# A change to a kernel

A Trainium2 kernel in Tile. Each change is traced through the code before it is run; then its result is given, and at the end why.

## The inputs

From the reference program:

~~~python
D_MODEL = 1024
BATCH = 1
SEQ = 1024
DEPTH = 1
DEC_BATCH = 1
DEC_SEQ = 32
PAST_LEN = 512
CHUNK = 64
Q_BLOCK = 128
PLE_DIM = 256
EPS = 1e-6
A_HEADS = D_MODEL // 128
A_DIM = 64
A_VDIM = 2 * A_DIM
R_HEADS = D_MODEL // 128
R_DK = 64
R_DV = 128
ROPE_BASE = 10000.0
D_FF = -(-8 * D_MODEL // (3 * 256)) * 256
IN_WIDTHS = (
    A_HEADS * 2 * A_DIM,
    A_HEADS * 2 * A_DIM,
    A_HEADS * A_VDIM,
    R_HEADS * R_DK,
    R_HEADS * R_DK,
    R_HEADS * R_DV,
    R_HEADS * R_DV,
    D_MODEL,
    D_MODEL,
)
IN_WIDTH = sum(IN_WIDTHS)
kernel_name = "diffattn_retention_gated_stream_step"
_drawn_inputs = setup_inputs
def setup_inputs(seed: int = 0) -> dict:
    key = jax.random.key(seed)
    ks = jax.random.split(key, 24)
    f32 = jnp.float32
    def nrm(k, shape, s):
        return jax.random.normal(k, shape, f32) * s
    def gain(k, shape):
        return 1.0 + 0.02 * jax.random.normal(k, shape, f32)
    return {
        "x_prompt": nrm(ks[0], (BATCH, SEQ, D_MODEL), 1.0),
        "x_sample": nrm(ks[1], (DEC_BATCH, DEC_SEQ, D_MODEL), 1.0),
        "cache_attn_k": nrm(ks[2], (DEPTH, DEC_BATCH, PAST_LEN, A_HEADS, 2 * A_DIM), 1.0),
        "cache_attn_v": nrm(ks[3], (DEPTH, DEC_BATCH, PAST_LEN, A_HEADS, A_VDIM), 1.0),
        "state_ret": nrm(ks[4], (DEPTH, DEC_BATCH, R_HEADS, R_DK, R_DV), 0.5),
        "p_prompt": nrm(ks[5], (DEPTH, BATCH, SEQ, PLE_DIM), 1.0),
        "p_sample": nrm(ks[6], (DEPTH, DEC_BATCH, DEC_SEQ, PLE_DIM), 1.0),
        "w_in": nrm(ks[7], (DEPTH, D_MODEL, IN_WIDTH), D_MODEL ** -0.5),
        "g_mix_norm": gain(ks[8], (DEPTH, D_MODEL)),
        "g_q_norm": gain(ks[9], (DEPTH, A_DIM)),
        "g_k_norm": gain(ks[10], (DEPTH, A_DIM)),
        "lam_q": nrm(ks[11], (DEPTH, 2, A_DIM), 0.1),
        "lam_k": nrm(ks[12], (DEPTH, 2, A_DIM), 0.1),
        "g_sub_norm": gain(ks[13], (DEPTH, A_VDIM)),
        "g_ret_norm": gain(ks[14], (DEPTH, R_HEADS, R_DV)),
        "w_o": nrm(ks[15], (DEPTH, D_MODEL, D_MODEL), D_MODEL ** -0.5),
        "g_ffn_norm": gain(ks[16], (DEPTH, D_MODEL)),
        "w_ff_gate": nrm(ks[17], (DEPTH, D_MODEL, D_FF), D_MODEL ** -0.5),
        "w_ff_up": nrm(ks[18], (DEPTH, D_MODEL, D_FF), D_MODEL ** -0.5),
        "w_ff_down": nrm(ks[19], (DEPTH, D_FF, D_MODEL), D_FF ** -0.5),
        "g_ple_norm": gain(ks[20], (DEPTH, D_MODEL)),
        "w_ple": nrm(ks[21], (DEPTH, PLE_DIM, D_MODEL), PLE_DIM ** -0.5),
        "w_ple_gate": nrm(ks[22], (DEPTH, D_MODEL, D_MODEL), D_MODEL ** -0.5),
    }
def setup_inputs(seed=0):
    import zlib
    import numpy as np
    out = dict(_drawn_inputs(seed))
    spreads = {}
    factors = {'g_q_norm': 6.523,
     'lam_k': 8.0,
     'g_sub_norm': 6.88,
     'g_ret_norm': 8.0,
     'g_ffn_norm': 4.478,
     'g_ple_norm': 8.0}
    for name, (base, spread) in spreads.items():
        noise = np.random.default_rng([zlib.crc32(name.encode()), seed]).standard_normal(out[name].shape)
        drawn = base * np.exp(spread * noise) if base else spread * noise
        out[name] = __import__('jax').numpy.asarray(drawn.astype(out[name].dtype))
    for name, factor in factors.items():
        out[name] = (out[name] * factor).astype(out[name].dtype)
    return out
~~~

## The kernel

This version passes the check below. Parts that the changes do not touch are left out, as marked.

~~~python
import math
from contextlib import ExitStack
import numpy as np
import concourse.bass as bass
import concourse.bass_isa as bass_isa
import concourse.tile as tile
from concourse import mybir
from concourse._compat import with_exitstack
F32 = mybir.dt.float32
F16 = mybir.dt.float16
BF16 = mybir.dt.bfloat16
I32 = mybir.dt.int32
# ... lines 13 to 17 left out
P = 128
D = 1024
KD = D // P
T = 1056
TP = 1024
TS = 32
NT = 9
H = 8
# ... lines 26 to 28 left out
CH = 352
NCH = 3
NW = 4
WIDTH = (352, 352, 176, 176)
# ... lines 33 to 36 left out
NEG = -3.0e38
# ... lines 38 to 52 stand in the diff
def DM(mb):
    return {"D": mb * 2.9}
def X(us):
    return {"D": us}
def xbar(tiles):
    return 1.15 + 0.006 * tiles
def landed(tiles):
    return ("delay", 1.3 + 0.02 * tiles)
def either(*ds):
    out = {}
    for d in ds:
# ... lines 64 to 71 stand in the diff
        self.ready, self.n, self.now = [], 0, 0.0
    def add(self, gen, prio=0, at=None):
        self.n += 1
        self._step([gen, prio, self.n, self.now if at is None else at, None, False], None)
    def _step(self, c, value):
        while True:
# ... lines 78 to 83 left out
            if isinstance(spec, dict):
                if c[5] and "M" not in spec:
                    c[3] += LAT
                elif "M" in spec and not c[5]:
                    c[3] += MARGIN
# ... lines 89 to 91 left out
            kind, key = spec
            if kind == "get":
                pool = self.buffers[key]
                if not pool:
                    self.waiting[key].append(c)
# ... lines 97 to 100 left out
            elif kind == "put":
                if self.waiting[key]:
                    w = self.waiting[key].pop(0)
# ... lines 104 to 107 left out
                else:
                    self.buffers[key].append(c[3])
            elif kind == "later":
                self.add(iter_later(*key), c[1], c[3])
            elif kind == "set":
                self.events[key] = c[3]
                t = c[3]
                for w in self.sleepers.pop(key, []):
# ... lines 116 to 118 left out
            elif kind == "prio":
                c[1] = key
            elif kind == "delay":
                c[3] += key
            elif kind == "wait":
                if key not in self.events:
                    self.sleepers.setdefault(key, []).append(c)
                    return
                c[3] = max(c[3], self.events[key])
    def run(self):
        while self.ready:
            best = None
# ... lines 131 to 142 stand in the diff
def iter_later(key, us):
    yield ("delay", us)
    yield ("put", key)
def drain(gen):
    spec = next(gen, None)
    while spec is not None:
        try:
            spec = gen.send(next(iter(spec)) if isinstance(spec, dict) else None)
# ... lines 151 to 153 left out
def kernel_body(
# ... lines 155 to 166 left out
    ckT: bass.AP,
    cv: bass.AP,
# ... lines 169 to 179 left out
):
    nc = tc.nc
    DT = tc.tile_pool
# ... lines 183 to 187 left out
    mix_d = dram.tile([H, P, 2, T], F16, name="mix_d")
# ... lines 189 to 191 left out
    def p2of(out, src, n, tag, norm=False):
        c = sm(n, tag + "c")
        yield V(n)
        nc.vector.tensor_scalar(out=c, in0=src, scalar1=1e-6 if tag == "gn" else 1e-36 if norm else 1e-18,
# ... lines 196 to 213 left out
    mixun = const.tile([P, H], F32, name="mixun")
# ... lines 215 to 221 left out
    def spread_max(amax, n, tag, at_bank=None):
        if at_bank is None:
            yield ("wait", "id")
        key, pool = at_bank or ("o", ps_o)
        yield ("get", key)
# ... lines 227 to 233 stand in the diff
            row = mc[0:1]
# ... lines 235 to 241 left out
    def weight_scale(amax, n, gi, tag, pool=True, norm=False, total=False, at_bank=None):
        p2 = sm(n, tag + "p2", 3)
        if total:
            if at_bank is None:
                yield ("wait", "id")
            key, psum = at_bank or ("o", ps_o)
            yield ("get", key)
            yield M(0.06)
            ps = psum.tile([P, 512], F32, tag=key, name="mt")[:, 0:1]
            nc.tensor.matmul(out=ps, lhsT=ones16, rhs=amax, start=True, stop=True)
            yield ("delay", 0.3 if at_bank else 0.0)
            yield from p2of(p2, ps, n, tag, norm)
            yield ("put", key)
        elif pool:
            yield G(0, 0.1)
# ... lines 257 to 287 left out
    def norm_steps(acc, dg, tag, split, late=0, W=CH):
# ... lines 289 to 315 left out
    def square_sum(pool, xf, k0, k1, acc, W=CH):
        for k in range(k0, k1):
            sq = acc if k == 0 else pool.tile([P, W], F32, tag="sq", name="sq")
            nc.scalar.activation(sq, xf(k), AF.Square)
# ... lines 320 to 325 stand in the diff
    def load_block_steps(src, w, b, gi, tag, rowf, out, tail=False, due=None, late=None, hold=None):
        yield ("get", "st")
        st = stage()[:, 0:KD * 256].rearrange("p (k c) -> p k c", k=KD)
        if due == 0:
            if b:
                yield ("wait", "wl0")
            for q in range(4):
                yield DM(0.25)
                nc.sync.dma_start(out=st[:, 2 * q:2 * q + 2], in_=src[:, 2 * q:2 * q + 2])
            yield ("set", "wl%d" % b)
        else:
            yield DM(1.0)
            nc.sync.dma_start(out=st, in_=src)
            yield ("delay", 3.0)
        norm = rowf is None and not tail
        am4 = sm(4, "wam4", 3)
        am8 = sm(8, "wam8%d" % b, 1) if rowf is not None else None
        for q in range(4):
# ... lines 344 to 346 left out
            if norm:
                if q % 2:
                    yield S(1024, 0.24)
# ... lines 350 to 356 stand in the diff
                nc.vector.tensor_reduce(out=am8[:, 2 * q:2 * q + 2], in_=sq, axis=AX.X, op=ALU.max, apply_absolute_value=True)
# ... lines 358 to 364 left out
        else:
            nc.vector.tensor_reduce(out=am, in_=am4 if rowf is None else am8, axis=AX.X, op=ALU.max)
        s, d = yield from weight_scale(am, 1, gi, tag + str(b), tail, norm, norm)
# ... lines 368 to 412 left out
    with ExitStack() as pa:
# ... lines 414 to 499 left out
        def const_b():
            yield ("wait", ("n", 0))
            yield ("get", "th")
            yield ("get", "z")
            rows_sb = wk.tile([P, 3, P], F32, tag="th", name="th").rearrange("p a c -> p (a c)")
# ... lines 505 to 509 left out
            yield ("delay", 2.0)
# ... lines 511 to 516 left out
            nc.vector.tensor_reduce(out=gam, in_=rows_sb[:, 0:256].rearrange("p (a c) -> p a c", a=2),
                                    axis=AX.X, op=ALU.max, apply_absolute_value=True)
# ... lines 519 to 533 left out
            yield V(2)
# ... lines 535 to 546 stand in the diff
            nc.scalar.activation(le, ls, AF.Exp)
# ... lines 548 to 568 left out
            yield ("put", "th")
            yield ("put", "z")
            yield ("set", "const")
        def norm_x(i):
# ... lines 573 to 582 left out
            yield ("get", "xc")
# ... lines 584 to 586 left out
            yield ("delay", 3.0)
# ... lines 588 to 601 left out
            if i == 0:
                yield ("set", ("n", 0))
            if i == 0:
                yield ("wait", "id")
            for b in range(2):
# ... lines 607 to 611 left out
                if b:
                    yield ("put", "xc")
                    xdone.append(i)
                    if len(xdone) == NT:
# ... lines 616 to 624 stand in the diff
        def project(w, ps, i, s):
            t0 = i * P
            if i < NT - 1:
                for k in range(KD):
# ... lines 629 to 632 left out
                    xhi = xh[:, k, 0, t0:t0 + P]
                    nc.tensor.matmul(out=ps, lhsT=xhi, rhs=w[:, k, 0], start=(k == 0), stop=False)
                    nc.tensor.matmul(out=ps, lhsT=xhi, rhs=w[:, k, 1], start=False, stop=False)
                    nc.tensor.matmul(out=ps, lhsT=xh[:, k, 1, t0:t0 + P], rhs=w[:, k, 0], start=False, stop=(k == KD - 1))
# ... lines 637 to 646 left out
        def fold(i, ps):
            if i < NT - 1:
                return ps, "pj"
            yield ("get", "su")
            yield S(P)
# ... lines 652 to 658 stand in the diff
                nc.tensor.transpose(out=ps[:, g * P:g * P + P], in_=suz[:, g], identity=id32)
# ... lines 660 to 666 stand in the diff
            return r
        def prep_head_a(h, w, e):
# ... lines 669 to 671 left out
            if h > 1:
# ... lines 673 to 680 stand in the diff
            nc.vector.tensor_scalar(out=do_p, in0=dA[1], scalar1=lun, scalar2=_f(2.0 ** 20), op0=ALU.mult, op1=ALU.mult)
# ... lines 682 to 684 left out
            yield ("set", ("pa", h))
        def cache_steps(h, dA, e):
# ... lines 687 to 697 stand in the diff
            sq = pp_.tile([P, 1024], F32, tag="p", name="csq").bitcast(BF16)
            for m, (n, src) in enumerate(((1024, st[:, 0:1024]), (512, st[:, 1024:1536]))):
                yield ("prio", 2 if due - at[0] > FAR else -2)
                yield S(n, 0.24)
                nc.scalar.activation(sq[:, 0:n], src, AF.Square, accum_out=am[:, m:m + 1])
            yield ("put", "p")
            yield ("get", "o")
            yield M(0.06)
# ... lines 706 to 712 stand in the diff
            nc.vector.scalar_tensor_tensor(out=ar[:, 1:2], in0=dv, scalar=dv, in1=pt[:, 1:2], op0=ALU.mult, op1=ALU.max)
# ... lines 714 to 737 left out
            for m in range(2):
                yield ("prio", 2 if due - at[0] > FAR else -2)
                yield S(512, 0.08)
                nc.scalar.activation(kcs[:, m], kc[:, m], AF.Copy, scale=s[:, 0:1])
                yield V(512, 1.0, 0.06)
                nc.vector.scalar_tensor_tensor(out=kcs[:, 2 + m], in0=kc[:, m], scalar=s[:, 0:1], in1=kcs[:, m],
                                               op0=ALU.mult, op1=ALU.subtract)
            yield S(512, 0.08)
            nc.scalar.activation(vcs[:, :, 0], vc, AF.Copy, scale=s[:, 1:2])
            yield V(512, 1.0, 0.06)
            nc.vector.scalar_tensor_tensor(out=vcs[:, :, 1], in0=vc, scalar=s[:, 1:2], in1=vcs[:, :, 0],
# ... lines 749 to 751 left out
            yield ("set", ("cache", h))
        def attend(key, i, R, q4, sblocks, masked, vblocks, NK, sc_ap, do_ap):
# ... lines 754 to 756 left out
            for ms in ((0, 1),) if NK <= 512 else ((0,), (1,)):
                yield ("get", "sc")
                yield M(len(ms) * (2 * NK / 2400.0 + 0.03))
                ps = ps_s.tile([P, 1024], F32, tag="sc", name="sc")
                for m in ms:
                    for b0, n, kts in sblocks:
                        o = ps[0:R, 512 * ms.index(m) + b0:512 * ms.index(m) + b0 + n]
                        nc.tensor.matmul(out=o, lhsT=q4[:, m, 0:R], rhs=kts[:, m], start=True, stop=False)
                        if masked and b0 + n == NK:
                            nc.tensor.matmul(out=o[:, n - 64:n], lhsT=mrow[:, 0:R], rhs=mneg, start=False, stop=False)
                        nc.tensor.matmul(out=o, lhsT=q4[:, m, 0:R], rhs=kts[:, 2 + m], start=False, stop=True)
# ... lines 768 to 774 stand in the diff
                g = yield either(V(1, 1.0, 0.06), G(1, 0.2))
                ENG[g].tensor_scalar(out=nb[0:R, mc], in0=nm[0:R, mc], scalar1=sc_ap[0:R], scalar2=None, op0=ALU.mult)
                for m in ms:
                    yield ("get", "p")
                    yield S(NK, 0.14)
                    pt = pp_.tile([P, 1024], F32, tag="p", name="p")
                    if NK % P and not m:
                        nc.gpsimd.memset(pt[:, NK:NK + P - NK % P], 0.0)
                    p0 = 512 * ms.index(m)
                    nc.scalar.activation(pt[0:R, 0:NK], ps[0:R, p0:p0 + NK], AF.Exp, bias=nb[0:R, m:m + 1], scale=sc_ap[0:R],
# ... lines 785 to 794 left out
            p0, p1 = pm[0][0:R, 0:NK], pm[1][0:R, 0:NK]
            yield V(NK, 1.0, 0.06)
# ... lines 797 to 801 left out
            NB = nb_ * P
            pf = pm[1].bitcast(F16)
            hi, lo, src = pf[0:R, 0:NB], pf[0:R, NB:2 * NB], pm[0][0:R, 0:NB]
            g = yield either(S(NB, 0.05), V(NB, 1.0, 0.06))
            if g == "S":
                nc.scalar.activation(hi, src, AF.Copy, scale=lsc[0:R])
            else:
                nc.vector.tensor_scalar(out=hi, in0=src, scalar1=lsc[0:R], scalar2=None, op0=ALU.mult)
# ... lines 810 to 847 left out
        def rotary(h, i, R, zr):
# ... lines 849 to 851 left out
            yield G(128)
# ... lines 853 to 855 left out
            yield G(128)
# ... lines 857 to 859 left out
            yield G(64)
            nc.gpsimd.tensor_tensor(out=qkv[0:R, :, 0], in0=ta[0:R, :, 0], in1=tb[0:R, :, 1], op=ALU.subtract)
            yield G(64)
            nc.gpsimd.tensor_tensor(out=qkv[0:R, :, 1], in0=ta[0:R, :, 1], in1=tb[0:R, :, 0], op=ALU.add)
        def values(h, i, R, ps, kv, zr, dA, e, buf, key):
            yield ("prio", -1)
            t0 = i * P
            yield S(P, 0.05)
            nc.scalar.activation(kv[0:R, 1], ps[0:R, 256:384], AF.Copy, scale=dA[1][0:R])
# ... lines 869 to 873 left out
            for b in range(2):
# ... lines 875 to 881 stand in the diff
            yield ("prio", 1)
            yield ("set", ("v",) + key)
            yield from rotary(h, i, R, zr)
            yield ("put", "rot")
            yield ("set", ("rot", h, i))
        def unit_a(h, i, ps, dA, e):
            R, RT = P, P if i < NT - 1 else TS
            t0 = i * P
# ... lines 890 to 898 left out
            yield ("get", "kv")
            kv = wk.tile([P, 2, P], F32, tag="kv", name="kv", bufs=3)
            if h * NT + i >= NQ:
                yield ("wait", ("ret",) + divmod(h * NT + i - NQ, NT))
            yield ("get", "rot")
            zr = wk.tile([P, P], F32, tag="zr", name="zr")
            flow.add(values(h, i, R, ps, kv, zr, dA, e, buf, (h, i)), 1)
            yield ("prio", 0)
            zg = z.rearrange("p a (b c) -> p (a b) c", b=2)
            yield ("get", "sqz")
# ... lines 909 to 915 stand in the diff
            r = yield from rms_small(ss, R, 4, "qk")
            g = yield either(G(256), V(256))
            ENG[g].tensor_tensor(out=zg[0:R], in0=zg[0:R], in1=r[0:R].unsqueeze(2).broadcast_to([R, 4, 64]), op=ALU.mult)
            g = yield either(G(256), V(256))
            ENG[g].tensor_tensor(out=z[0:R], in0=z[0:R], in1=gqk[0:R], op=ALU.mult)
# ... lines 921 to 928 stand in the diff
            yield ("get", "qst")
# ... lines 930 to 945 left out
            yield X(xbar(2 * R // 16))
            nc.sync.dma_start_transpose(out=q4[:, :, 0:R], in_=rows[:, 0:256])
            yield X(xbar(4 * RT // 16))
            nc.sync.dma_start_transpose(out=kT[:, :, t0:t0 + RT], in_=rows[0:RT, 256:768])
            yield landed(4 * RT // 16)
            yield ("put", "qst")
            if i < NT - 1:
                if i:
                    yield ("wait", ("k", h, i - 1))
                yield ("set", ("k", h, i))
                NK = t0 + P
                sblocks = [(b0, min(512, NK - b0), kT[:, :, b0:min(b0 + 512, NK)]) for b0 in range(0, NK, 512)]
                yield from attend((h, i), i, R, q4, sblocks, True, [(P, vh[:, j, 0], vh[:, j, 1]) for j in range(i + 1)],
                                  NK, scs, e["do_p"])
            else:
                sblocks = [(0, PAST, e["kcs"]), (PAST, TS, kT[:, :, t0:t0 + TS])]
# ... lines 962 to 965 left out
            yield ("set", ("oa", h, i))
        def prep_head_b(h, w, e):
# ... lines 968 to 970 left out
            if h > 1:
# ... lines 972 to 978 stand in the diff
            bd = sm(1, "bd")
# ... lines 980 to 997 left out
            yield ("set", ("pb", h))
            if h + 1 == H:
                yield ("set", "mixun")
        def retention(h, i, R, vr, e, box):
            yield ("wait", ("rot", h, i))
            yield ("get", "o")
            yield M(0.11)
# ... lines 1005 to 1013 stand in the diff
                yield ("wait", ("S",) + divmod(h * NT + i - 1, NT))
# ... lines 1015 to 1019 left out
# ... lines 1020 to 1026 stand in the diff
            nc.tensor.matmul(out=por, lhsT=inn[0:R, 0:R], rhs=vr[0:R], start=(S_in is None), stop=True)
# ... lines 1028 to 1034 stand in the diff
                nc.vector.tensor_scalar(out=Sq, in0=pr[0:64, 384:512], scalar1=gT, scalar2=None, op0=ALU.mult)
            else:
                nc.vector.tensor_tensor(out=Sq, in0=S_in[0:64], in1=pr[0:64, 384:512], op=ALU.add)
                yield V(128, 0.5)
                nc.vector.tensor_scalar(out=Sq, in0=Sq, scalar1=gT, scalar2=None, op0=ALU.mult)
            yield ("put", "o")
# ... lines 1041 to 1047 stand in the diff
            yield ("wait", ("pb", h))
# ... lines 1049 to 1051 left out
            yield ("get", "ret")
# ... lines 1053 to 1055 left out
            yield ("get", "th")
            yield S(P, 0.05)
            th = wk.tile([P, 3, P], F32, tag="th", name="th")
            nc.scalar.activation(th[0:R, 0], ps[0:R, 128:256], AF.Tanh, scale=hdB[0:R, 0:1])
# ... lines 1060 to 1066 stand in the diff
            yield ("put", buf)
# ... lines 1068 to 1070 left out
            yield ("put", "ret")
            por = box[0]
            yield S(P, 0.0)
            sq = wk.tile([P, P], F32, tag="sqj", name="sqj", bufs=1)
# ... lines 1075 to 1081 stand in the diff
            g = yield either(G(P), V(P))
            ENG[g].tensor_tensor(out=of[0:R], in0=gu[0:R], in1=of[0:R], op=ALU.mult)
            yield V(P)
            nc.vector.scalar_tensor_tensor(out=of[0:R], in0=th[0:R, 2], scalar=1.0, in1=of[0:R], op0=ALU.add, op1=ALU.mult)
# ... lines 1086 to 1088 left out
            nc.vector.scalar_tensor_tensor(out=mx[0:R], in0=th[0:R, 1], scalar=1.0, in1=oa[0:R, (h * NT + i) % NQ], op0=ALU.add, op1=ALU.mult)
            yield ("set", ("mx", h, i))
            yield ("put", "th")
            g = yield either(G(P), V(P))
            ENG[g].tensor_tensor(out=mx[0:R], in0=mx[0:R], in1=of[0:R], op=ALU.add)
            yield ("get", "ms")
            yield S(P, 0.05)
            ms = wk.tile([P, 2, P], F16, tag="ms", name="ms")
            nc.scalar.activation(ms[:, 0], mx, AF.Copy, scale=smx)
            yield V(P, 1.0, 0.06)
            nc.vector.scalar_tensor_tensor(out=ms[:, 1], in0=mx, scalar=smx, in1=ms[:, 0], op0=ALU.mult, op1=ALU.subtract)
            yield ("get", "mix")
            mt = hp.tile([P, 2, P], F16, tag="mixT", name="mixT", bufs=4)
            yield X(xbar(2 * RT // 16))
# ... lines 1103 to 1111 stand in the diff
            def steps(b0, b1):
                if b0 == 0:
                    yield ("get", "w")
                    res.extend(pair_tile())
                    yield ("set", ("wt", ab, h))
                yield ("wait", ("wt", ab, h))
                for b in range(b0, b1):
                    yield from load_block_steps(win[h, 2 * ab + b], res[0], b, 0, "wAB"[1 + ab], None, res[1],
                                                due=h * NT + ab * (LAG if h else 9))
                    yield ("set", ("w", ab, h, b))
# ... lines 1122 to 1126 left out
        tail = dict(wos=[None, None])
        def load_wo_0():
# ... lines 1129 to 1131 left out
            tail["wos"][0] = w, d
            for j in range(2):
                yield from load_block_steps(wo[j], w, j, None, "o", mixun, d)
            yield ("set", "wo0")
        def load_wo_1(j):
            yield ("wait", "wo0")
            yield ("wait", "ple")
            def late():
                if j == 0:
                    yield ("get", "w")
                    tail["wos"][1] = pair_tile()
                    yield ("set", "wo1")
                yield ("wait", "wo1")
                tail["wos"][1][1][j] = d[j]
                return tail["wos"][1][0]
            d = [None, None]
            if j:
                tail["hold"] = {}
            yield from load_block_steps(wo[2 + j], None, j, None, "o", mixun, d, late=late, hold=tail["hold"] if j else None)
        def load_ple():
# ... lines 1152 to 1154 left out
            for n, (src, c, o) in enumerate(((pT, T, 0), (wple, D, 4 * T))):
# ... lines 1156 to 1159 left out
                nc.sync.dma_start(out=st, in_=src)
                yield ("delay", 2.0)
# ... lines 1162 to 1170 stand in the diff
                for k, cs in cuts:
# ... lines 1172 to 1182 left out
            tail["ple"] = parts + [d]
            yield ("set", "ple")
        def ple(part):
            yield ("wait", "ple")
            pp16, wp16, pd = tail["ple"]
            for m in (2 * part,):
                for pair in (((m, 0), (m, 1)), ((m + 1, 0), (m + 1, 1)), ((m, 2), (m + 1, 2))):
                    for n, (j, c) in enumerate(pair):
                        yield ("get", "pj")
                        yield M(0.89)
                        pp = ps_j.tile([P, 512], F32, tag="pj", name="pj")[:, 0:CH]
                        js, cs = slice(j * P, (j + 1) * P), slice(c * CH, (c + 1) * CH)
                        for k in range(2):
# ... lines 1196 to 1202 stand in the diff
                            nc.scalar.activation(pws[:, n], pp, AF.Copy, scale=pd)
# ... lines 1204 to 1207 left out
                    if c < 2:
                        nc.sync.dma_start(out=pw_d[j, :, 0:2 * CH], in_=pws.rearrange("p a t -> p (a t)"))
                    else:
                        nc.sync.dma_start(out=pw_d[m:m + 2, :, 2 * CH:3 * CH].rearrange("m p t -> p m t"), in_=pws)
                    yield ("later", ("p", 2.2))
        def last_mix():
            for i in range(NT):
                yield ("wait", ("b", H - 1, i))
            nc.sync.dma_start(out=tail["mixs"][:, H - 1], in_=mix_d[H - 1])
        def stream():
            env, wAs, wBs = {}, {0: []}, {}
            flow.add(const_a(), 0)
            flow.add(const_c(), 0)
# ... lines 1221 to 1226 left out
            for s in range(NT * H + LAG):
                at[0] = s
                h, i = divmod(s, NT)
                if h < H:
# ... lines 1231 to 1244 left out
                    if i == 4 and h + 1 < H:
# ... lines 1246 to 1249 left out
                    if i == 4 and h + 1 == H:
# ... lines 1251 to 1260 left out
                    yield ("set", ("pA", s + 1))
# ... lines 1262 to 1264 left out
                if s >= LAG:
# ... lines 1266 to 1271 left out
                    ps = ps_j.tile([P, 512], F32, tag="pj", name="pj")
                    yield from project(wBs[h][0], ps, i, s)
                    if (h, i) == (H - 1, NT - 1):
                        tail["mixs"] = xh_pool.tile([P, KD, 2, T], F16, tag="xh", name="mixs")
                        for j in range(H - 1):
                            nc.sync.dma_start(out=tail["mixs"][:, j], in_=mix_d[j])
                        flow.add(last_mix(), 0)
                    flow.add(unit_b(h, i, ps, wBs[h][1], env[h]), 0)
                    if i == NT - 1:
                        yield ("put", "w")
# ... lines 1282 to 1288 stand in the diff
            flow.add(stream(), 3)
# ... lines 1290 to 1292 left out
    def bank():
        return psb.tile([P, 512], F32, tag="ps", name="ps")[:, 0:CH]
# ... lines 1295 to 1298 left out
    with ExitStack() as pc:
# ... lines 1300 to 1304 left out
        def down_mm(ps, wt, js, c, first=True, last=True):
            cs = slice(c * CH, (c + 1) * CH)
# ... lines 1307 to 1313 left out
        with ExitStack() as pw:
# ... lines 1315 to 1318 left out
            xc = pb.enter_context(DT(name="xcB", bufs=4))
            wos = tail["wos"]
            mixs = xh1 = tail["mixs"]
# ... lines 1322 to 1329 left out
            ROWS = (1, 2)
            def parts16(key, out, src):
                p, name, k = key
                n, CW = ROWS[p], WIDTH[2 * p]
# ... lines 1334 to 1338 left out
            def sums(c, k):
                p, CW = c // 2, WIDTH[c]
# ... lines 1341 to 1359 left out
                else:
                    for j in range(n):
                        yield ("wait", ("o", 0, "t2", k + j))
                    t2 = xfs[0][:, lo, 0:CW]
# ... lines 1364 to 1372 left out
            def residual(c):
                p, odd = divmod(c, 2)
                CW = WIDTH[c]
                cs = span(c)
                xf = xc.tile([P, KD, CW], F32, tag="xf%d" % p, name="xf", bufs=2)
# ... lines 1378 to 1380 left out
                n = ROWS[p]
# ... lines 1382 to 1388 stand in the diff
                    nc.sync.dma_start(out=x1_d[m, :, cs], in_=xf[:, m])
# ... lines 1390 to 1393 left out
                    yield S(n * CW, 0.05)
                    sq = wkb.tile([P, CH], F32, tag="sq", name="sq")[:, 0:n * CW] if m >= n else acc
                    nc.scalar.activation(sq.rearrange("p (a c) -> p a c", a=n), xf[:, m + 1 - n:m + 1], AF.Square)
                    if m >= n:
                        yield V(n * CW)
# ... lines 1399 to 1401 left out
                yield ("delay", 2.0 if c + 1 < NW else 0.5)
                yield M(0.3)
                B = CW // 4
                ps = pss.tile([P, 512], F32, tag="ss", name="ss")
                for b in range(4):
# ... lines 1407 to 1416 stand in the diff
                dg = wkb.tile([P, CH], F32, tag="dg", name="dg")[:, 0:CW]
# ... lines 1418 to 1420 left out
                yield ("delay", 2.0 if c + 1 < NW else 0.5)
                yield M(0.5)
# ... lines 1423 to 1429 stand in the diff
                    if k % n:
# ... lines 1431 to 1437 left out
            def split(j, w, s, i, src):
                yield S(HK * P, 0.18)
                nc.scalar.activation(w[:, i, 0], src, AF.Copy, scale=s)
                yield ("delay", 0.4)
                yield V(HK * P, 1.0, 0.06)
                nc.vector.scalar_tensor_tensor(out=w[:, i, 1], in0=src, scalar=s, in1=w[:, i, 0], op0=ALU.mult, op1=ALU.subtract)
                yield ("set", ("gw", j, i))
            def comb_w(out, in0, in1, op):
                yield G(HK * P, 0.1)
                nc.gpsimd.tensor_tensor(out=out, in0=in0, in1=in1, op=op)
                yield ("delay", 0.6)
            def load_gu(j):
# ... lines 1450 to 1453 left out
                yield ("delay", 2.0)
                yield ("get", "w")
                yield ("delay", 0.6)
# ... lines 1457 to 1493 left out
            def load_dn(m):
# ... lines 1495 to 1529 left out
                yield ("set", ("dn", m))
            def gu_out(key, j, cs, pg, pu):
                hd, CW = gus[j][1], WIDTH[2 * key[1]]
                yield ("get", "th")
                yield S(CW, 0.15)
                th = tp.tile([P, CH], F32, tag="th", name="th", bufs=2)[:, 0:CW]
                nc.scalar.activation(th, pg, AF.Tanh, scale=hd)
                yield V(CW)
                nc.vector.scalar_tensor_tensor(out=th, in0=th, scalar=1.0, in1=pg, op0=ALU.add, op1=ALU.mult)
                yield V(CW)
                nc.vector.scalar_tensor_tensor(out=th, in0=th, scalar=_f(2.0 ** -28), in1=pu, op0=ALU.mult, op1=ALU.mult)
                hi = a_row(j)[:, 0, cs]
                yield S(CW, 0.05)
                nc.scalar.activation(hi, th, AF.Copy, scale=_f(2.0 ** -11))
                yield V(CW)
                nc.vector.scalar_tensor_tensor(out=a_row(j)[:, 1, cs], in0=hi, scalar=-2048.0, in1=th,
                                               op0=ALU.mult, op1=ALU.add)
                yield ("put", "th")
                yield ("set", ("go",) + key)
            def gu_sums(j, p):
                ca, cb = span(2 * p), span(2 * p + 1)
                CW = WIDTH[2 * p]
                def sn(tag):
                    return tp.tile([P, CH], F32, tag=tag, name=tag, bufs=2)[:, 0:CW]
                def product(n):
                    yield ("wait", ("pp", j, p, n))
# ... lines 1556 to 1562 stand in the diff
                    ps = yield from product(n)
                    yield S(CW, 0.03)
# ... lines 1565 to 1572 left out
                yield V(CW)
# ... lines 1574 to 1617 left out
            def stream_bc():
# ... lines 1619 to 1621 left out
                for c in range(NW):
# ... lines 1623 to 1629 left out
                    for m in range(KD):
# ... lines 1631 to 1634 left out
                        ms = slice(m % 4 * P, (m % 4 + 1) * P)
# ... lines 1636 to 1742 left out
    with ExitStack() as pe:
# ... lines 1744 to 1746 left out
        for c in range(NCH):
# ... lines 1748 to 1752 left out
            for m in range(KD):
                if c + 1 < NCH and m == 3:
                    norm2(wk, accs[c + 1], xts[c + 1], c + 1)
                ms = slice(m % 4 * P, (m % 4 + 1) * P)
                wt = wps[m // 4][0]
                n = 2 if (c, m) == (NCH - 1, KD - 1) else 1
                for j in range(n):
# ... lines 1760 to 1766 left out
                    th = wk.tile([P, CH], F32, tag="th", name="th")[:, js]
# ... lines 1768 to 1792 left out
def _layout(i):
# ... lines 1794 to 1822 left out
    cv = a["cache_attn_v"][0, 0].reshape(4, P, H, P)
# ... lines 1824 to 1834 left out
def _assemble(yT, kvo, ro):
    y = yT.reshape(D, T).T
    kv = kvo.transpose(2, 1, 0, 3)
# ... lines 1838 to 1857 left out
~~~

## The check

Each version is built for the chip and then run in the instruction-level simulator with its race detector on. The run must end, and the outputs must be finite and agree with the reference within bounds. A version can fail by a data race, a semaphore race, a deadlock, NaN or inf, wrong values, a read of memory that it has not written, or a refusal by the build. The simulator fills memory that was never written with NaN and refuses most reads of bytes that still belong to an earlier tile. Tile gives a tile its slot at its first write; tiles of one tag take their slots in the order in which the code first writes them, while other ready work may be reordered; a deadlock over slots is found when the kernel is built. The race detector takes semaphore waits and drains, with what follows from them, as order. Queue order serves between TensorE's matmuls and transposes, except in the row-tile case below; on another engine it does not order a compute instruction's write after an earlier compute instruction's read, whatever the distance. It also counts as data races, when nothing orders them, two engines on one PSUM bank and 32-partition quadrant, reads included; two matmuls from different row tiles of one tiling mode into one bank and quadrant; and two Pool instructions in which different Q7 cores both read or both write the same 16 partitions, the cores being counted from each operand's start partition. A wait on an engine's compute instruction covers its earlier compute instructions. Most reads of SBUF or PSUM bytes last written under another tensor's name are refused, padding included.

## Change 1, to the kernel above

~~~diff
--- before.py
+++ after.py
@@ -38,15 +38,21 @@
 LAG = 4
 NQ = 6
 FAR = 4
-MARGIN = 0.3
+MARGIN = 0.8
 def _f(x):
     return float(x)
 LAT = 0.13
+class Own(float):
+    pass
 def V(n, f=1.0, x=0.0):
+    return {"V": Own(0.07 + x + f * n / 960.0)}
+def VP(n, f=1.0, x=0.0):
     return {"V": 0.07 + x + f * n / 960.0}
 def S(n, x=0.0):
     return {"S": 0.1 + x + n / 1200.0}
 def G(n, x=0.0):
+    return {"G": Own(0.15 + x + 0.0021 * n)}
+def GP(n, x=0.0):
     return {"G": 0.15 + x + 0.0021 * n}
 def M(us):
     return {"M": us}
@@ -64,8 +70,10 @@
         out.update(d)
     return out
 class Flow:
-    def __init__(self, buffers):
+    def __init__(self, buffers, shared=False):
+        self.shared = shared
         self.free = {e: 0.0 for e in "MVSGD"}
+        self.port = {"V": 0.0, "G": 0.0}
         self.buffers = {k: [0.0] * n for k, n in buffers.items()}
         self.waiting = {k: [] for k in buffers}
         self.events, self.sleepers = {}, {}
@@ -131,12 +139,16 @@
             for c in self.ready:
                 for e, us in c[4].items():
                     start = max(c[3], self.free[e])
+                    if self.shared and isinstance(us, Own):
+                        start = max(start, self.port["G" if e == "V" else "V"])
                     k = (start + 0.0 if len(c[4]) == 1 else start + 0.3 * us, c[1], c[2])
                     if best is None or k < best[0]:
                         best = (k, c, e, start, us)
             _, c, e, start, us = best
             self.ready.remove(c)
             self.free[e] = start + us
+            if isinstance(us, Own):
+                self.port[e] = start + us
             c[3] = start + us + (0.0 if e == "M" else LAT)
             self._step(c, e)
         assert not self.sleepers and not any(self.waiting.values())
@@ -227,7 +239,7 @@
         yield M(0.1)
         pt = pool.tile([P, 512], F32, tag=key, name="mt")
         nc.tensor.transpose(out=pt[0:n, 0:P], in_=amax, identity=id32)
-        yield V(P)
+        yield VP(P)
         mc = sm(1, tag + "mc")
         nc.vector.tensor_reduce(out=mc[0:n], in_=pt[0:n, 0:P], axis=AX.X, op=ALU.max)
         if n == 1:
@@ -320,6 +332,13 @@
             if k:
                 nc.vector.tensor_tensor(out=acc, in0=acc, in1=sq, op=ALU.add)
     ENG = {"V": nc.vector, "S": nc.scalar, "G": nc.gpsimd}
+    def store(out, in_, key, us):
+        yield ("delay", us)
+        yield X(0.5)
+        nc.sync.dma_start(out=out, in_=in_)
+        if key:
+            yield ("delay", 2.5)
+            yield ("put", key)
     def copy(e, out, in_):
         (nc.scalar.copy if e == "S" else ENG[e].tensor_copy)(out, in_)
     at = [0]
@@ -350,7 +369,7 @@
                     nc.scalar.activation(w[:, 2 * q - 2:2 * q + 2, 1, 256 * b:256 * b + 256].bitcast(BF16),
                                          st[:, 2 * q - 2:2 * q + 2], AF.Square, accum_out=am4[:, q // 2:q // 2 + 1])
                 continue
-            yield V(512)
+            yield VP(512)
             if rowf is None:
                 nc.vector.tensor_reduce(out=am4[:, q:q + 1], in_=sq, axis=AX.XY, op=ALU.max, apply_absolute_value=True)
             else:
@@ -535,12 +554,12 @@
             nc.vector.tensor_scalar(out=kbound, in0=gam[:, 1:2], scalar1=64.0, scalar2=gam[:, 1:2], op0=ALU.mult, op1=ALU.mult)
             yield V(128)
             nc.vector.tensor_scalar(out=gsub, in0=rows_sb[:, 256:384], scalar1=_f(1.0 - LAM_INIT), scalar2=None, op0=ALU.mult)
-            yield V(128)
+            yield VP(128)
             nc.vector.tensor_reduce(out=mb_a, in_=gsub, axis=AX.X, op=ALU.max, apply_absolute_value=True)
             yield V(128)
             nc.vector.tensor_tensor(out=lam_sb[:, 0], in0=lam_sb[:, 0], in1=lam_sb[:, 1], op=ALU.mult)
             ls = sm(2, "ls")
-            yield V(128)
+            yield VP(128)
             nc.vector.tensor_reduce(out=ls, in_=lam_sb[:, 0].rearrange("p (b c) -> p b c", b=2), axis=AX.X, op=ALU.add)
             le = sm(2, "le")
             yield S(2)
@@ -616,9 +635,9 @@
                         yield ("put", "w")
                 ks = slice(4 * b, 4 * b + 4)
                 hi, lo = [xh[:, ks, a, i * P:i * P + P] if i < NT - 1 else xs[:, ks, a * TS:(a + 1) * TS] for a in range(2)]
-                g = yield either(S(4 * R), V(4 * R))
+                g = yield either(S(4 * R), VP(4 * R))
                 copy(g, hi, pt)
-                yield V(4 * R)
+                yield VP(4 * R)
                 nc.vector.tensor_tensor(out=lo, in0=pt, in1=hi, op=ALU.subtract)
                 yield ("put", "o")
             yield ("set", ("x", i))
@@ -652,7 +671,7 @@
             su = wk.tile([P, 4, TS], F32, tag="su", name="su", bufs=1)
             psv = ps[:, 0:8 * TS].rearrange("p (g a c) -> p g a c", g=4, a=2)
             nc.scalar.copy(su, psv[:, :, 1])
-            yield V(P)
+            yield VP(P)
             nc.vector.tensor_tensor(out=suz[:, :, 0:TS], in0=psv[:, :, 0], in1=su, op=ALU.add)
             yield M(0.5)
             for g in range(4):
@@ -660,7 +679,7 @@
             yield ("put", "su")
             return ps, "pj"
         def rms_small(ss, R, n, tag):
-            yield G(0, 0.5 + 0.2 * n)
+            yield GP(0, 0.5 + 0.2 * n)
             r = sm(n, tag + "r", 6)
             nc.gpsimd.tensor_scalar(out=ss[0:R], in0=ss[0:R], scalar1=EPS, scalar2=None, op0=ALU.add)
             nc.gpsimd.tensor_tensor(out=r[0:R], in0=ss[0:R], in1=neghalf[0:R, 0:n], op=ALU.pow)
@@ -673,8 +692,10 @@
                 yield ("wait", ("b", h - 2, NT - 1))
             dA = w[1]
             s0 = s02[:, h % 2]
+            yield X(0.5)
             nc.sync.dma_start(out=s0[0:64], in_=st0[h])
             gr = hp.tile([P, P], F32, tag="grn", name="grn", bufs=2)
+            yield X(0.5)
             nc.sync.dma_start(out=gr, in_=grn[h])
             yield V(1, 1.0, 0.08)
             do_p = sm(1, "dop")
@@ -687,11 +708,11 @@
             yield ("get", "st")
             st = stage()
             kc = st[:, 0:1024].rearrange("p (m c) -> p m c", m=2)
-            nc.sync.dma_start(out=kc[0:64], in_=ckT[h])
-            nc.sync.dma_start(out=kc[64:128], in_=ckT[h])
             vc = st[:, 1024:1536].rearrange("p (a c) -> p a c", a=4)
-            nc.sync.dma_start(out=vc, in_=cv[h])
-            yield ("delay", 6.0)
+            for dst, src in ((kc[0:64], ckT[h]), (kc[64:128], ckT[h]), (vc, cv[h])):
+                yield X(0.9)
+                nc.sync.dma_start(out=dst, in_=src)
+            yield ("delay", 4.0)
             am = sm(2, "cam")
             due = h * NT + NT - 1
             yield ("get", "p")
@@ -706,7 +727,7 @@
             pt = ps_o.tile([P, 512], F32, tag="o", name="mt")[:, 0:2]
             nc.tensor.matmul(out=pt, lhsT=ones16, rhs=am.bitcast(BF16).rearrange("p (c t) -> p c t", t=2)[:, :, 1], start=True, stop=True)
             ar = sm(2, "car")
-            yield V(1, 1.0, 0.3)
+            yield VP(1, 1.0, 0.3)
             nc.vector.tensor_tensor(out=ar[:, 0:1], in0=pt[:, 0:1], in1=kbound, op=ALU.max)
             dv = sm(1, "cdv")
             nc.vector.tensor_scalar(out=dv, in0=dA[1], scalar1=_f(2.0 ** 35), scalar2=None, op0=ALU.mult)
@@ -768,7 +789,7 @@
                 if m:
                     yield ("put", "q4")
                     yield ("set", ("s",) + key)
-                yield V(NK * len(ms))
+                yield VP(NK * len(ms))
                 mc = slice(ms[0], m + 1)
                 pv = ps[0:R, 0:512 * len(ms)].rearrange("p (m c) -> p m c", m=len(ms))[:, :, 0:NK] if NK <= 512 else ps[0:R, 0:NK]
                 nc.vector.tensor_reduce(out=nm[0:R, mc], in_=pv, axis=AX.X, op=ALU.max, negate=True)
@@ -875,7 +896,7 @@
                 yield S(64, 0.05)
                 nc.scalar.activation(zr[0:R, 64 - 64 * b:128 - 64 * b], ps[0:R, 384 + 64 * b:448 + 64 * b], AF.Copy,
                                      scale=e["ddec"][0:R, b:b + 1])
-            yield V(P)
+            yield VP(P)
             nc.vector.scalar_tensor_tensor(out=vh[0:R, i, 1], in0=ps[0:R, 256:384], scalar=vs_, in1=vh[0:R, i, 0],
                                            op0=ALU.mult, op1=ALU.subtract)
             yield ("put", buf)
@@ -909,7 +930,7 @@
             yield S(256)
             sq = wk.tile([P, 4, 64], F32, tag="sqz", name="sqz")
             nc.scalar.activation(sq[0:R], zg[0:R], AF.Square, scale=0.125)
-            yield V(256)
+            yield VP(256)
             ss = sm(4, "qss", 6)
             nc.vector.tensor_reduce(out=ss[0:R], in_=sq[0:R], axis=AX.X, op=ALU.add)
             yield ("put", "sqz")
@@ -921,8 +942,7 @@
             yield ("wait", ("v", h, i))
             yield G(128)
             nc.gpsimd.tensor_tensor(out=kv[0:R, 0], in0=z[0:R, 1], in1=kun[0:R].broadcast_to([R, P]), op=ALU.mult)
-            nc.sync.dma_start(out=kvo[h, t0:t0 + RT], in_=kv[0:RT])
-            yield ("later", ("kv", 3.0))
+            flow.add(store(kvo[h, t0:t0 + RT], kv[0:RT], "kv", 2.0))
             if i == NT - 1:
                 yield V(P, 0.5)
                 nc.vector.tensor_scalar(out=z[0:R, 1], in0=z[0:R, 1], scalar1=e["kre"][0:R], scalar2=None, op0=ALU.mult)
@@ -972,7 +992,7 @@
                 yield ("wait", ("b", h - 2, NT - 1))
             mbr = sm(1, "mbr")
             dB = w[1]
-            yield V(128)
+            yield VP(128)
             nc.vector.tensor_reduce(out=mbr, in_=e["gr"], axis=AX.X, op=ALU.max, apply_absolute_value=True)
             yield V(1)
             nc.vector.tensor_scalar(out=mbr, in0=mbr, scalar1=dB[0], scalar2=_f(2.0 ** 31), op0=ALU.mult, op1=ALU.mult)
@@ -1005,9 +1025,9 @@
             pr = ps_o.tile([P, 512], F32, tag="o", name="pr")
             nc.tensor.transpose(out=pr[:, 0:P], in_=qk[:, (h * NT + i) % NQ], identity=id32)
             q0 = qz[(h * NT + i) % 2]
-            g = yield either(V(128), S(128, -0.06))
+            g = yield either(VP(128), S(128, -0.06))
             copy(g, q0[0:64], pr[64:128, 0:P])
-            g = yield either(V(128), S(128, -0.06))
+            g = yield either(VP(128), S(128, -0.06))
             qT = wk.tile([P, P], F32, tag="qT", name="qT")
             copy(g, qT, pr[:, 0:P])
             if h or i:
@@ -1020,7 +1040,7 @@
             if S_in is not None:
                 nc.tensor.matmul(out=por, lhsT=q0, rhs=S_in, start=True, stop=False)
             nc.tensor.matmul(out=pr[:, 384:512], lhsT=qk[:, (h * NT + i) % NQ], rhs=vr, start=True, stop=True)
-            yield V(128)
+            yield VP(128)
             inn = wk.tile([P, P], F32, tag="inn", name="inn")
             nc.vector.tensor_tensor(out=inn[0:R, 0:R], in0=pr[0:R, 256:256 + R], in1=cmask[0:R, 0:R], op=ALU.mult)
             yield M(0.22)
@@ -1028,7 +1048,7 @@
             box.append(por)
             yield ("set", ("ret", h, i))
             gT = _f((1.0 - 2.0 ** (-5 - h)) ** (P if i < NT - 1 else TS))
-            yield V(128)
+            yield VP(128)
             Sn = S2[:, (h * NT + i) % 2]
             Sq = Sn[0:64]
             if S_in is None:
@@ -1041,7 +1061,7 @@
             e["S"] = Sn
             yield ("set", ("S", h, i))
             if i >= NT - 2:
-                nc.sync.dma_start(out=ro[i - (NT - 2), h], in_=Sq)
+                flow.add(store(ro[i - (NT - 2), h], Sq, None, 1.0))
         def unit_b(h, i, ps, dB, e):
             R, RT = P, P if i < NT - 1 else TS
             t0 = i * P
@@ -1060,7 +1080,7 @@
             yield S(256, 0.05)
             nc.scalar.activation(th[0:R, 1:3], ps[0:R, 256:512].rearrange("p (a c) -> p a c", a=2), AF.Tanh,
                                  scale=hdB[0:R, 1:2])
-            yield V(P)
+            yield VP(P)
             gu = wk.tile([P, P], F32, tag="gu", name="gu")
             nc.vector.scalar_tensor_tensor(out=gu[0:R], in0=th[0:R, 0], scalar=1.0, in1=ps[0:R, 128:256],
                                            op0=ALU.add, op1=ALU.mult)
@@ -1075,7 +1095,7 @@
             ss = sm(1, "rss", 6)
             nc.scalar.activation(sq[0:R], por, AF.Square, scale=_f(P ** -0.5), accum_out=ss[0:R])
             r = yield from rms_small(ss, R, 1, "or")
-            yield V(P, 1.0, 0.06)
+            yield VP(P, 1.0, 0.06)
             of = wk.tile([P, P], F32, tag="orf", name="orf", bufs=3)
             nc.vector.scalar_tensor_tensor(out=of[0:R], in0=por, scalar=r[0:R], in1=e["gr"][0:R], op0=ALU.mult, op1=ALU.mult)
             yield ("put", "o")
@@ -1103,9 +1123,7 @@
             nc.sync.dma_start_transpose(out=mt[:, :, 0:RT], in_=ms[0:RT].rearrange("p a c -> p (a c)"))
             yield landed(2 * RT // 16)
             yield ("put", "ms")
-            yield X(0.05)
-            nc.sync.dma_start(out=mix_d[h, :, :, t0:t0 + RT], in_=mt[:, :, 0:RT])
-            yield ("later", ("mix", 2.2))
+            flow.add(store(mix_d[h, :, :, t0:t0 + RT], mt[:, :, 0:RT], "mix", 1.0))
             yield ("put", "B")
             yield ("set", ("b", h, i))
         def load_w(h, ab, res, prio, split=False):
@@ -1162,9 +1180,9 @@
                 am4 = sm(4, "wam4", 3)
                 cuts = [(k, slice(c // 2 * j, c // 2 * (j + 1))) for k in range(2) for j in range(2)]
                 for q, (k, cs) in enumerate(cuts):
-                    yield V(c // 2)
+                    yield VP(c // 2)
                     nc.vector.tensor_reduce(out=am4[:, q:q + 1], in_=st[:, k, cs], axis=AX.X, op=ALU.max, apply_absolute_value=True)
-                yield V(4)
+                yield VP(4)
                 am = sm(1, "wam", 3)
                 nc.vector.tensor_reduce(out=am, in_=am4, axis=AX.X, op=ALU.max)
                 s, d = yield from weight_scale(am, 1, None, "ple%d" % n, False)
@@ -1196,7 +1214,7 @@
                             mm3(pp, wp16[:, 0, k, js], wp16[:, 1, k, js], pp16[:, 0, k, cs], pp16[:, 1, k, cs], k == 0, k == 1)
                         if n == 0:
                             yield ("get", "p")
-                        g = yield either(S(CH), V(CH))
+                        g = yield either(S(CH), VP(CH))
                         if n == 0:
                             pws = pp_.tile([P, 1024], F32, tag="p", name="pws")[:, 0:2 * CH].rearrange("p (a t) -> p a t", a=2)
                         if g == "S":
@@ -1282,7 +1300,7 @@
             for part in range(4):
                 flow.add(ple(part), 6)
         flow = Flow(dict(pj=3, sc=1, o=3, p=5, A=5, B=3, w=3, st=2, mix=4, z=3, kv=3, rot=2, sqz=2, qst=2, q4=2, aT=2, of=2,
-                         ret=2, th=2, xc=3, su=1, ms=2))
+                         ret=2, th=2, xc=3, su=1, ms=2), True)
         flow.buffers["w"].pop()
         with tc.manual_schedule(engines={mybir.EngineType.PE, mybir.EngineType.DVE, mybir.EngineType.Activation,
                                          mybir.EngineType.Pool}):
@@ -1382,7 +1400,7 @@
                 acc = wkb.tile([P, CH], F32, tag="acc", name="acc")[:, 0:n * CW]
                 for m in range(KD):
                     yield ("wait", ("wo", c, m))
-                    yield V(CW, 1.0, 0.08)
+                    yield VP(CW, 1.0, 0.08)
                     nc.vector.scalar_tensor_tensor(out=xf[:, m], in0=banks[c, m], scalar=wos[m // 4][1][m % 4 // 2], in1=xf[:, m],
                                                    op0=ALU.mult, op1=ALU.add)
                     yield ("put", "ps")
@@ -1407,10 +1425,10 @@
                     for j in range(n):
                         nc.tensor.matmul(out=ps[0:B, CW + b:CW + b + 1], lhsT=acc[:, j * CW + b * B:j * CW + (b + 1) * B],
                                          rhs=ones32[:, 0:1], start=(j == 0), stop=(j + 1 == n))
-                yield V(4, 1.0, 0.1)
+                yield VP(4, 1.0, 0.1)
                 v = sm(4, "nbv")
                 nc.vector.tensor_scalar(out=v[0:B], in0=ps[0:B, CW:CW + 4], scalar1=_f(1.0 / D), scalar2=EPS, op0=ALU.mult, op1=ALU.add)
-                yield G(4, 0.2)
+                yield GP(4, 0.2)
                 r = sm(4, "nbr")
                 nc.gpsimd.tensor_tensor(out=r[0:B], in0=v[0:B], in1=neghalf[0:B], op=ALU.pow)
                 yield V(CW)
@@ -1423,7 +1441,7 @@
                 nc.tensor.matmul(out=ps[:, 0:CW], lhsT=ones32[0:B], rhs=dg[0:B], start=True, stop=True)
                 yield ("put", "acc")
                 for k in (0, 4, 1, 5, 2, 6, 3, 7):
-                    yield V(CW, 1.0, 0.08)
+                    yield VP(CW, 1.0, 0.08)
                     nc.vector.scalar_tensor_tensor(out=xf[:, k], in0=xf[:, k], scalar=gS[:, 1, k:k + 1], in1=ps[:, 0:CW],
                                                    op0=ALU.mult, op1=ALU.mult)
                     k += 1 - n
@@ -1556,7 +1574,7 @@
                     yield ("delay", 0.25)
                     return banks[j, p, n]
                 def comb(out, in0, ps, op=ALU.add):
-                    yield V(CW, 1.0, 0.06)
+                    yield VP(CW, 1.0, 0.06)
                     nc.vector.tensor_tensor(out=out, in0=in0, in1=ps, op=op)
                 u, q, ga, gb_ = sn("snu"), sn("snq"), sn("sna"), sn("snb")
                 for n, t in enumerate((u, q)):
~~~

### Trace

1. The diff, in order.
   - `MARGIN` 0.3 to 0.8: host-side time estimate only.
   - `Own(float)`, `VP`, `GP`: `V` and `G` costs become `Own`; the new pair returns plain floats.
   - `Flow.__init__`: adds `shared` and a `port` dict with keys V and G.
   - `Flow.run`: an `Own` cost also waits on the other engine's port time, and the port is updated.
   - `spread_max`, `load_block_steps`, `const_b`, `norm_x`, `fold`, `values`, `unit_a`, `prep_head_b`, `retention`, `unit_b`, `load_ple`, `ple`, `residual`, `comb`, `attend`, `rms_small`, cache steps: `V` to `VP` or `G` to `GP`; no operands change.
   - `store(out, in_, key, us)`: new generator: delay, `X(0.5)`, DMA on sync, optional delay 2.5 and `put`.
   - `prep_head_a`: `X(0.5)` before the loads of `s0` and `gr`.
   - `cache_steps`: three loads in a loop with `X(0.9)`, then delay 4.0.
   - `unit_a`: the `kvo` DMA moves into `store(..., "kv", 2.0)`.
   - `retention`: the `ro` DMA moves into `store(..., None, 1.0)`.
   - `unit_b`: the `mix_d` DMA moves into `store(..., "mix", 1.0)`.
   - Main `Flow(...)`: gets `True`.

2. Cost classes. Could `Own` break arithmetic? `start + us` and `0.3 * us` on a float subclass give plain floats. `self.port["G" if e == "V" else "V"]` is evaluated only for costs from `V` or `G`, so both keys exist. `either(S(..), VP(..))` merges dicts as before, and `drain` takes `next(iter(spec))`, an engine key. Nothing here names memory.

3. Emission order changes. A different choice by `Flow.run` changes which engine an `either` takes and how instructions interleave. Dependencies for tiles are tracked from the emitted order, and the generators keep slots apart with `get`/`put` and events. The real question is whether every reader still has its writer emitted first, which matters where a write left its generator.

4. `cache_steps`. The destinations are `kc[0:64]`, `kc[64:128]` and `vc`, all views of `st`, taken after `get "st"`. `vc = st[:, 1024:1536]` is now defined before the loop. All three DMAs are emitted before `yield ("delay", 4.0)` and before the Square of `st[:, 0:1024]` and `st[:, 1024:1536]`. The readers stay in the same generator, so they come after.

5. `prep_head_a`. The yields in front of `s0` and `gr` let others run. The head's event `("pa", h)` is set at the end, after both DMAs. `st0[h]` still lands in `s02[:, h % 2]`, and the wait on `("b", h - 2, NT - 1)` precedes it. `e["gr"]` is read by `prep_head_b`; its registration in `e` lies in unprinted lines, so that link cannot be settled. The printed part shows no new unwritten read.

6. `kv` store. `kv[0:R, 0]` is emitted before `flow.add(store(...))`; `kv[0:R, 1]` is written in `values`, and `("wait", ("v", h, i))` stands before. The slot is returned by `yield ("put", "kv")` only after the DMA in `store` is emitted. With bufs=3 and kv=3 tokens, a fourth tile cannot be first written before that put. The view held by the generator therefore stays live.

7. `ro` store. Source `Sq = S2[:, (h*NT+i) % 2][0:64]`, for i = 7 and 8. For h=0, i=7 the index is 7, parity 1; the next write of parity 1 is index 9 (h=1, i=0). There is no token on it. Could the DMA be emitted after the overwrite? `store` becomes ready 1.0 us after the state write and needs 0.5 us of D. Index 9 needs indices 8 and 9 to go through transposes, copies, matmuls and `V` steps, and each is gated by `("S", ...)` of its predecessor. The estimate puts the store first unless D is backlogged; a backlog is possible but cannot be computed from the printed code. This remains a weak suspicion.

8. `mix_d` store, old order. Formerly the DMA writing `mix_d[h, :, :, t0:t0 + RT]` was emitted, then `put "B"`, then `("set", ("b", h, i))`. So event b implied that the write had been emitted.

9. `mix_d` store, new order. `flow.add(store(...))` calls `_step`: `delay` adds 1.0, then `X(0.5)` is a dict, so the generator is parked until `run` picks it. Control returns to `unit_b`, which yields `put "B"` and `set ("b", h, i)`, with no engine cost between. Event b now precedes the DMA's emission.

10. Who relies on b? `last_mix`: `for i in range(NT): yield ("wait", ("b", H - 1, i))`, then immediately `nc.sync.dma_start(out=tail["mixs"][:, H - 1], in_=mix_d[H - 1])`. It is added in `stream` at (7, 8), before `unit_b(7, 8)` is added, so it must sleep on `("b", 7, 8)` or on another unfinished unit of head 7.

11. Wake-up. The `set` branch pops the sleepers; the three lines after its `for` are unprinted. `self.ready` holds generators with an engine cost, which `last_mix` never yields, and a `wait` whose event exists just continues in `_step`. The woken generator thus runs straight through to its DMA while the last unit's `set` is being handled.

12. Could the store slip in between? It is picked only by `run`, after the current `_step` returns. Take unit (7, 8) finishing last: t0 = 1024, RT = 32. Read of `mix_d[7]`, columns 0 to 1055, is emitted first; write of `mix_d[7, :, :, 1024:1056]` second. If another unit is last, its own columns are missing instead. Either way at least one slice of `mix_d[7]` is unwritten at the read.

13. Does Tile repair this? It tracks accesses in traced order: a read followed by a write is write-after-read, so the write waits for the read. That is ordered, not a race. The DRAM tile `mix_d` has no earlier contents for those columns, and only this store writes them. The output projection then takes `mixs` as an operand.

14. The reads of heads 0 to 6, `mix_d[j]` in `stream` at (7, 8). The latest writer is (6, 8), nine units earlier; with three B tokens its unit is long finished and its 1.0 us delay is over. These look sound.

15. Weighing. The fault in step 12 follows from host-side order on every schedule. It is met as a DMA reading DRAM bytes never written, which hold the NaN fill. The `ro` suspicion in step 7 is only possible. The forecast is a read of unwritten memory, with NaN as the nearest alternative label.

Verdict before the run: it reads memory that it has not written, or goes out of bounds (chance of passing: 6 in 100).

### Result

The version produced NaN or inf.

~~~text
NonfiniteError: mix_d_65 has 8192 nan elements, 3.0303030303030303%
~~~

## Trying a fix

Steps 9 to 12 found it: 8192 = 128 × 2 × 32, and 32/1056 is 3.03%, the slice `mix_d[7, :, :, 1024:1056]`. Readers need an event set after the DMA in `store`. The `mix_d[j]` loads and the `S2` rewrite, the risk of step 7, lack one too.

~~~diff
--- before.py
+++ after.py
@@ -333,8 +333,10 @@
                 nc.vector.tensor_tensor(out=acc, in0=acc, in1=sq, op=ALU.add)
     ENG = {"V": nc.vector, "S": nc.scalar, "G": nc.gpsimd}
-    def store(out, in_, key, us):
+    def store(out, in_, key, us, done=None):
         yield ("delay", us)
         yield X(0.5)
         nc.sync.dma_start(out=out, in_=in_)
+        if done:
+            yield ("set", done)
         if key:
             yield ("delay", 2.5)
@@ -1049,4 +1051,6 @@
             yield ("set", ("ret", h, i))
             gT = _f((1.0 - 2.0 ** (-5 - h)) ** (P if i < NT - 1 else TS))
+            if h and i < 2:
+                yield ("wait", ("rod", h - 1, NT - 2 + i))
             yield VP(128)
             Sn = S2[:, (h * NT + i) % 2]
@@ -1062,5 +1066,5 @@
             yield ("set", ("S", h, i))
             if i >= NT - 2:
-                flow.add(store(ro[i - (NT - 2), h], Sq, None, 1.0))
+                flow.add(store(ro[i - (NT - 2), h], Sq, None, 1.0, ("rod", h, i)))
         def unit_b(h, i, ps, dB, e):
             R, RT = P, P if i < NT - 1 else TS
@@ -1124,5 +1128,5 @@
             yield landed(2 * RT // 16)
             yield ("put", "ms")
-            flow.add(store(mix_d[h, :, :, t0:t0 + RT], mt[:, :, 0:RT], "mix", 1.0))
+            flow.add(store(mix_d[h, :, :, t0:t0 + RT], mt[:, :, 0:RT], "mix", 1.0, ("mixd", h, i)))
             yield ("put", "B")
             yield ("set", ("b", h, i))
@@ -1231,5 +1235,5 @@
         def last_mix():
             for i in range(NT):
-                yield ("wait", ("b", H - 1, i))
+                yield ("wait", ("mixd", H - 1, i))
             nc.sync.dma_start(out=tail["mixs"][:, H - 1], in_=mix_d[H - 1])
         def stream():
@@ -1293,4 +1297,6 @@
                         tail["mixs"] = xh_pool.tile([P, KD, 2, T], F16, tag="xh", name="mixs")
                         for j in range(H - 1):
+                            for t in range(NT):
+                                yield ("wait", ("mixd", j, t))
                             nc.sync.dma_start(out=tail["mixs"][:, j], in_=mix_d[j])
                         flow.add(last_mix(), 0)
~~~

Each `mixd` event is set after its DMA has been emitted, so every load of `mix_d` follows all nine writes of its head and Tile orders them. The `rod` waits keep both state stores ahead of the rewrite two indices later. A parked store needs only engine D, so no waiting cycle is visible. The remaining risk is a fault in left-out code, or one hidden behind the NaN, such as a schedule-dependent race; passing is likely. Chance of passing: 83 in 100.

The patched version passed the check.

The run confirms that with the event set after the DMA the NaN is gone; the patched version was not run on a chip. The fault is cured with the spawned stores kept. The `rod` waits and those for heads 0 to 6 were not tested alone and may be more order than needed; they give up some freedom of emission. That the slice is head 7's was inferred: the message names no head.

## Why change 1 failed

Two rules decide it: Tile's dependencies follow traced order, and by the code of `Flow` an event promises only what was emitted before its `set`. In the kernel before the change the DMA stood ahead of `("set", ("b", h, i))`, so a wait on `b` was enough. A chip would be harmed too: the emitted program loads those columns before they are stored, so the projection would take whatever HBM held (not run).

The trace in hindsight. Steps 9 to 12 decided it: the parked store, the `b` event set ahead of it, and `last_mix` running straight to its read. Only step 12's first case, with the last TS columns missing, fits the message; its other case would lack 128 columns, or 32768 elements. Step 15 put the unwritten read first and NaN as its nearest label; the check reported NaN.

Step 5 left open the unprinted registration of `e["gr"]`. The parking in step 9 and the wake-up in step 11 rest partly on unprinted lines of `_step`. Steps 7 and 14 rested on time estimates. The failing run reports nothing on the `ro` store of step 7, and the patched version guards it with waits, so neither run settles that doubt. The patched version also gives the heads of step 14 explicit waits.

To carry over. When a DMA is moved from a generator into a spawned one, list every reader of what it writes and every later writer of what it reads or writes. Check that each is still emitted after the DMA, for example by a wait on an event set after it, because Tile orders accesses by traced order. An event set earlier may stay where it is if none of these relies on it.
